# A change to a kernel

A Trainium2 kernel in Tile for eight cores. Each change is traced through the code before it is run; then its result is given, and at the end why.

## The inputs

From the reference program:

~~~python
D_MODEL = 1024
BATCH = 1
SEQ = 512
DEPTH = 2
SSD_HEADS = 16
SSD_HEAD_DIM = 64
SSD_INNER = SSD_HEADS * SSD_HEAD_DIM
SSD_GROUPS = 2
SSD_STATE = 128
SSD_CONV = 4
SSD_CHUNK = 128
SSD_CONV_CH = SSD_INNER + 2 * SSD_GROUPS * SSD_STATE
SB_HEADS = 16
SB_HEAD_DIM = 64
SB_INNER = SB_HEADS * SB_HEAD_DIM
SB_BLOCK = 128
HY_SPLITS = [SSD_INNER, SSD_INNER + SSD_CONV_CH, SSD_INNER + SSD_CONV_CH + SSD_HEADS,
             SSD_INNER + SSD_CONV_CH + SSD_HEADS + SB_INNER,
             SSD_INNER + SSD_CONV_CH + SSD_HEADS + 2 * SB_INNER]
HY_IN_COLS = SSD_INNER + SSD_CONV_CH + SSD_HEADS + 3 * SB_INNER
HY_MIX = SSD_INNER + SB_INNER
ML_HEADS = 8
ML_QK_DIM = 64
ML_V_DIM = 128
ML_QK = ML_HEADS * ML_QK_DIM
ML_V = ML_HEADS * ML_V_DIM
ML_CHUNK = 128
ML_GATE_CAP = 15.0
ML_SPLITS = [ML_QK, 2 * ML_QK, 2 * ML_QK + ML_V, 2 * ML_QK + 2 * ML_V,
             2 * ML_QK + 2 * ML_V + ML_HEADS]
ML_IN_COLS = 2 * ML_QK + 2 * ML_V + 2 * ML_HEADS
D_FF = 2816
~~~

The reference program's inputs, by name, type and shape, before any split over the cores:

~~~text
x: bfloat16 [1, 512, 1024]
norm_w: bfloat16 [2, 2, 1024]
hy_in_w: bfloat16 [1, 1024, 5648]
ssd_conv_w: bfloat16 [1, 4, 1536]
ssd_conv_b: bfloat16 [1, 1536]
ssd_dt_bias: bfloat16 [1, 16]
ssd_a_log: bfloat16 [1, 16]
ssd_d: bfloat16 [1, 16]
ssd_norm_w: bfloat16 [1, 1024]
sb_q_norm_w: bfloat16 [1, 64]
sb_k_norm_w: bfloat16 [1, 64]
hy_out_w: bfloat16 [1, 2048, 1024]
ml_in_w: bfloat16 [1, 1024, 3088]
ml_i_b: bfloat16 [1, 8]
ml_f_b: bfloat16 [1, 8]
ml_norm_w: bfloat16 [1, 1024]
ml_out_w: bfloat16 [1, 1024, 1024]
ffn_up_w: bfloat16 [2, 1024, 5632]
ffn_conv_w: bfloat16 [2, 3, 5632]
ffn_conv_b: bfloat16 [2, 5632]
ffn_down_w: bfloat16 [2, 2816, 1024]
~~~

## The kernel

This version passes the check below. Parts that the changes do not touch are left out, as marked.

~~~python
from concourse import mybir
import concourse.bass as bass
A = mybir.ActivationFunctionType
O = mybir.AluOpType
BF = mybir.dt.bfloat16
F32 = mybir.dt.float32
S8 = ("core_a", "core_b", "hbm")
NEG = -1e30
G8 = [list(range(8))]
UNITS = [[[(0, 0, 0, 256), (1, 256, 128, 128)]],
         [[(2, 0, 256, 256), (3, 256, 384, 128)], [(0, 0, 256, 256), (1, 256, 256, 256)]]]
AG = "R p f -> S p R f"
# ... lines 13 to 25 left out
def kernel(tc, ins, outs):
    nc = tc.nc
    V, P, T, SP, G = nc.vector, nc.scalar, nc.tensor, nc.sync, nc.gpsimd
    out = outs[0]
    x = ins["x"][0]
    def after(later, earlier, cls=mybir.DependencyClass.NoSync):
        tc.add_manual_dep(later.ins, earlier.ins.name, mybir.DependencyInfo(cls, mybir.DependencyReason.DATA), reason="order")
    with tc.sbuf_pool(name="cst", bufs=1) as cst, tc.sbuf_pool(name="wts", bufs=1) as wts, \
# ... lines 34 to 37 left out
        def wf():
            return wfp.tile([128, 512], F32, name="wf", tag="wf")
# ... lines 40 to 44 left out
        for H in range(2):
# ... lines 46 to 53 left out
        P.dma_start(out=pr0[0:8, :], in_=nw[0].rearrange("(k c) -> k c", k=8))
# ... lines 55 to 57 left out
        def wload(name, off, n, src, dst=None):
# ... lines 59 to 74 left out
        xown = big.tile([128, 4, 128], BF, name="xown")
# ... lines 76 to 80 left out
        def load_ffn(l):
            if l == 0:
                u = wts.tile([128, 8, 2, 352], BF, name=f"wup{l}")
            else:
                u = hyt[:].rearrange("p i f -> p (i f)")[:, 0:5632].rearrange("p (k g c) -> p k g c", k=8, g=2)
            src = ins["ffn_up_w"][l].rearrange("(k p) c -> p k c", p=128)
            r = []
            for gv in range(2):
                r.append(SP.dma_start(out=u[:, :, gv, :], in_=src[:, :, bass.ds(pid * 352 + 2816 * gv, 352)]))
            d = wts.tile([128, 8, 3, 128], BF, name=f"wdn{l}")
            ds_ = ins["ffn_down_w"][l].rearrange("(r q) c -> q r c", q=352)
            for j in range(3):
                n = 128 if j < 2 else 96
                r.append(SP.dma_start(out=d[0:n, :, j, :], in_=ds_[j * 128:j * 128 + n, :, :]))
            return u, d, r
        def load_ml():
# ... lines 97 to 99 left out
            r.append(wload("", pid * 128 + 1024, 128, mlw, dst=wvg[:, :, 0:128])[1])
            r.append(wload("", pid + 3072, 1, mlw, dst=wvg[:, :, 128:129])[1])
            r.append(wload("", pid + 3080, 1, mlw, dst=wvg[:, :, 129:130])[1])
            wqk = wts.tile([128, 8, 128], BF, name="wqk")
            r.append(wload("", pid * 64, 64, mlw, dst=wqk[:, :, 0:64])[1])
            r.append(wload("", pid * 64 + 512, 64, mlw, dst=wqk[:, :, 64:128])[1])
            wo, d = wload("wo", pid * 128 + 2048, 128, mlw)
            r.append(d)
            wml = wts.tile([128, 8, 128], BF, name="wml")
            r.append(SP.dma_start(out=wml[:], in_=ins["ml_out_w"][0].rearrange("(k p) c -> p k c", p=128)))
            return wvg, wqk, wo, wml, r
        def const(name, fill, dt, sel=None):
            c = cst.tile([128, 128], dt, name=name)
            G.memset(c[:], fill)
            if sel:
                pat, cm, op, f = sel
                G.affine_select(out=c[:], in_=c[:], pattern=[[pat, 128]], compare_op=op, fill=f, base=0, channel_multiplier=cm)
# ... lines 117 to 119 left out
        blk = cst.tile([128, 128], BF, name="blk")
        G.memset(blk[:], 0.0)
        G.memset(blk[0:64, 0:64], 1.0)
        G.memset(blk[64:128, 64:128], 1.0)
        eps = cst.tile([128, 1], F32, name="eps")
        G.memset(eps[:], 1e-6)
        mhalf = cst.tile([128, 2], F32, name="mhalf")
        G.memset(mhalf[:], -0.5)
        cw, cb = ins["ssd_conv_w"][0], ins["ssd_conv_b"]
        g4 = pida // 4
        P.dma_start(out=prc[0:4, 1:3, :], in_=cw[:, 1024:1536].rearrange("t (n g c) -> t n g c", n=2, g=2)[:, :, bass.ds(g4, 1), :].rearrange("t n o c -> t n (o c)"))
        P.dma_start(out=prc[4:5, 1:3, :], in_=cb[:, 1024:1536].rearrange("t (n g c) -> t n g c", n=2, g=2)[:, :, bass.ds(g4, 1), :].rearrange("t n o c -> t n (o c)"))
        P.dma_start(out=prc[0:4, 0, :], in_=cw[:, bass.ds(pida * 128, 128)])
        P.dma_start(out=prc[4:5, 0, :], in_=cb[:, bass.ds(pida * 128, 128)])
        for i, nm in ((0, "sb_q_norm_w"), (1, "sb_k_norm_w")):
            G.dma_start(out=pr1[i:i + 1, :].rearrange("o (h c) -> o h c", h=2), in_=ins[nm][0:1, :].unsqueeze(1).to_broadcast([1, 2, 64]))
        for i, nm in ((0, "ssd_dt_bias"), (2, "ssd_a_log"), (4, "ssd_d"), (6, "ml_i_b"), (7, "ml_f_b")):
            G.dma_start(out=hrow[:, i:i + (2 if i < 6 else 1)], in_=ins[nm][0:1, :])
        pidg = G.partition_id()
        G.dma_start(out=pr3[0:1, :], in_=ins["ssd_norm_w"][:, :])
        G.dma_start(out=pr3[1:2, :], in_=ins["ml_norm_w"][:, :])
        G.dma_start(out=pr3[2:6, :], in_=nw[:, bass.ds(pidg * 128, 128)])
        fcw, fcb = ins["ffn_conv_w"], ins["ffn_conv_b"]
        for l in range(2):
            G.dma_start(out=prf[0:6, l, :], in_=fcw[l].rearrange("t (g c) -> (t g) c", g=2)[:, bass.ds(pidg * 352, 352)])
            G.dma_start(out=prf[6:8, l, :], in_=fcb[l].rearrange("(g c) -> g c", g=2)[:, bass.ds(pidg * 352, 352)])
# ... lines 146 to 152 left out
        def params(rows, n, nm, w=128, behind=None):
            p = ps(BF, (128, 64))
            i = T.transpose(p[0:w, 0:n], rows, ident[0:n, 0:n])
            if behind is not None:
                after(i, behind)
            r = cst.tile([128, n], F32, name=nm)
# ... lines 159 to 161 left out
        def ex(name):
            return [big.tile([128, 8, 256], BF, name=f"{name}{H}") for H in range(2)]
        eSB, eSSD, eHa, eHb = ex("eSB"), ex("eSSD"), ex("eHa"), ex("eHb")
        dgt = big.tile([128, 9, 128], BF, name="dgt")
        xnb = big.tile([128, 32, 128], BF, name="xnb")
        xnT = xnb[:].rearrange("p i n -> p (i n)").rearrange("p (k f) -> p k f", k=8)
        eH = [eHa, eHb, eHa]
        eSt = [big.tile([8, 4, 256], BF, name=f"eSt{H}") for H in range(2)]
        eY = eSB
        shared = [*eSB, *eSSD, *eHa, *eHb, *eSt] + [eG[j][H] for j in range(3) for H in range(2)]
        for H in range(2):
            ss = wk.tile([128, 2], F32, name="ss")
            P.activation(eG[0][H][:].rearrange("p r f -> p (r f)")[:, 0:1024], xt[H][:, 0, :], A.Square, accum_out=ss[:, 0:1])
            V.scalar_tensor_tensor(out=eG[1][H][:].rearrange("p r f -> p (r f)")[:, 0:1024], in0=xt[H][:, 1, :], scalar=1.0, in1=xt[H][:, 1, :], op0=O.mult, op1=O.mult, accum_out=ss[:, 1:2])
            for tt in range(2):
                t = 2 * H + tt
                l1 = wk.tile([128, 1], F32, name="l1")
                P.activation(l1[:], ss[:, tt:tt + 1], A.Ln, scale=1.0 / 1024, bias=eps[:])
                rs = wk.tile([128, 1], F32, name="rs1")
                P.activation(rs[:], l1[:], A.Exp, scale=-0.5)
                xn = eHa[H][:].rearrange("p r f -> p (r f)")[:, tt * 1024:(tt + 1) * 1024]
                V.tensor_scalar(out=xn, in0=xt[H][:, tt, :], scalar1=rs[:], scalar2=None, op0=O.mult)
# ... lines 184 to 186 left out
                V.tensor_tensor(out=xnT[:, 0:5, t * 128:(t + 1) * 128], in0=p[:, 0:5, :],
                                in1=prm0[:, 0:5].unsqueeze(2).to_broadcast([128, 5, 128]), op=O.mult)
                for k in range(5, 8):
                    P.activation(xnT[:, k, t * 128:(t + 1) * 128], p[:, k, :], A.Copy, scale=prm0[:, k:k + 1])
        with tc.manual_schedule(engines={mybir.EngineType.PE, mybir.EngineType.Activation, mybir.EngineType.DVE}), \
                tc.collective(replica_groups=G8, shared_outs=[e[:] for e in shared], sems=36) as cc:
            sems = list(cc.sems)
            def bcast(dst, src, pat=AG):
# ... lines 195 to 203 stand in the diff
                P.activation(row[:], p[0:1, 0:256], A.Copy)
                bcast(eSt[H][:, slot, :], row[:], "R p f -> S (R p) f")
            def rstd(H, slot):
                p = ps()
                T.matmul(p[:, 0:256], ones[0:8, :], eSt[H][:, slot, :], start=True, stop=True)
                for tt in range(2):
                    T.matmul(p[:, 256 + tt:257 + tt], eSt[H][:, slot, tt * 128:(tt + 1) * 128], ones[0:8, 0:1], start=True, stop=True)
                r = wk.tile([128, 258], F32, name="rsf", bufs=2)
                P.activation(r[:], p[:, 0:258], A.Ln, scale=1.0 / 1024, bias=eps[:])
                P.activation(r[:], r[:], A.Exp, scale=-0.5)
                return r[:, 256:258], r[:, 0:256]
            def rstd_pool(H, slot):
                p = ps()
                for tt in range(2):
                    T.matmul(p[:, tt:tt + 1], eSt[H][:, slot, tt * 128:(tt + 1) * 128], ones[0:8, 0:1], start=True, stop=True)
                ms = wk.tile([128, 2], F32, name="ms", bufs=4)
                V.tensor_scalar(out=ms[:], in0=p[:, 0:2], scalar1=1.0 / 1024, scalar2=1e-6, op0=O.mult, op1=O.add)
                rc = wk.tile([128, 2], F32, name="rc", bufs=4)
                G.tensor_tensor(out=rc[:], in0=ms[:], in1=mhalf[:], op=O.pow)
                d = wk.tile([128, 2, 128], BF, name="rsd")
                for tt in range(2):
                    V.tensor_scalar(out=d[:, tt, :], in0=ident[:], scalar1=rc[:, tt:tt + 1], scalar2=None, op0=O.mult)
                return d
            def rstd_pool_row(d):
                p2 = ps()
                T.matmul(p2[:, 0:256], ones[:], d[:].rearrange("p t n -> p (t n)"), start=True, stop=True)
                rs = wk.tile([128, 256], BF, name="rs", bufs=2)
                P.activation(rs[:], p2[:, 0:256], A.Copy)
                return rs[:]
            def rsqrt(ap, scale, dt):
                ln = wf()
                P.activation(ln[:], ap, A.Ln, scale=scale, bias=eps[:])
                rs = wf() if dt == F32 else wb()
                i = P.activation(rs[:], ln[:], A.Exp, scale=-0.5)
# ... lines 238 to 240 left out
            qws = cst.tile([128, 1], F32, name="qws")
            V.tensor_scalar(out=qws[:], in0=prm[:, 0:1], scalar1=0.125, scalar2=None, op0=O.mult)
            diags = big.tile([128, 12, 128], BF, name="diags")
            for i in (4, 5, 6, 7, 8, 9, 10, 11, 0, 1, 2, 3):
                V.tensor_scalar(out=diags[:, i, :], in0=ident[:], scalar1=pconv[i // 4][:, i % 4:i % 4 + 1], scalar2=None, op0=O.mult)
# ... lines 246 to 253 left out
            hbf = cst.tile([128, 8], F32, name="hbf")
            aneg = cst.tile([128, 2], F32, name="aneg")
            dcol = cst.tile([128, 1], F32, name="dcol")
            v = big.tile([128, 4, 128], BF, name="v")
            dtr = wk.tile([128, 4, 2], F32, name="dtr")
            def qk_sq(p):
                sq = wb()
                P.activation(sq[:], p[:], A.Square)
                return sq
            def qk_norm(p, sq, col, nm):
                p2 = ps()
                T.matmul(p2[:], blk[:], sq[:], start=True, stop=True)
                rs, i = rsqrt(p2[:], 1.0 / 64, F32)
                o = big.tile([128, 512], BF, name=nm)
                V.scalar_tensor_tensor(out=o[:], in0=p[:], scalar=col, in1=rs[:], op0=O.mult, op1=O.mult)
                return o, i
            def v_half(hf):
# ... lines 271 to 276 left out
                V.tensor_tensor(out=dtr[:, 2 * hf:2 * hf + 2, :], in0=p[:, :, 128:130],
                                in1=hbf[:, 0:2].unsqueeze(1).to_broadcast([128, 2, 2]), op=O.add)
# ... lines 279 to 288 left out
            i_an = P.activation(aneg[:], hbf[:, 2:4], A.Exp)
            V.tensor_scalar(out=aneg[:], in0=aneg[:], scalar1=-1.0, scalar2=None, op0=O.mult)
            v_half(0)
            kT, last_nle = qk_norm(pk, sq_k, prm[:, 1:2], "kT")
            after(last_nle, i_an)
            v_half(1)
            def conv_in(w):
                p = projT(w)
                u = wk.tile([128, 515], BF, name="u")
# ... lines 298 to 300 left out
            def conv_mm(i, u):
                p2 = ps()
                for tap in range(4):
                    T.matmul(p2[:], diags[:, 4 * i + tap, :], u[:, tap:tap + 512], start=(tap == 0), stop=(tap == 3))
                return p2
            def ffn_params(l, eng):
                prmf[l] = [params(prf[:, l, j * 128:j * 128 + (128 if j < 2 else 96)], 8, f"prmf{l}{j}", 128 if j < 2 else 96) for j in range(3)]
                dgf[l] = dgt if l == 0 else xnb[:, 0:9, :]
                for j in range(3):
                    n = 128 if j < 2 else 96
                    for i in range(3):
                        eng.tensor_scalar(out=dgf[l][0:n, i * 3 + j, 0:n], in0=ident[0:n, 0:n], scalar1=prmf[l][j][0:n, 2 * i:2 * i + 1], scalar2=None, op0=O.mult)
            prmf, dgf = {}, {}
            conv = {}
            uB = conv_in(wB)
            dt_ = wk.tile([128, 4, 2], F32, name="dt_")
            sp_ins = [P.activation(dt_[:], dtr[:], A.Softplus)]
            after(sp_ins[0], last_nle)
            da = wk.tile([128, 4, 2], F32, name="da")
            V.tensor_tensor(out=da[:], in0=dt_[:], in1=aneg[:].unsqueeze(1).to_broadcast([128, 4, 2]), op=O.mult)
            pre = wk.tile([128, 4, 2], F32, name="pre")
            V.memset(pre[:, 0, :], 0.0)
            for t in range(1, 4):
                V.tensor_tensor(out=pre[:, t, :], in0=pre[:, t - 1, :], in1=da[:, t - 1, :], op=O.add)
            def cum(zp, unit, sps, fresh):
                first = fresh
                for i, off, t0, n in unit:
                    T.matmul(zp[:, off:off + n], Lneg[:], sps[i][0], start=first, stop=False, skip_group_check=True)
                    first = False
# ... lines 330 to 376 left out
            def sb_mm(H, h, ysb, ws):
                hs = slice(64 * h, 64 * h + 64)
                first = True
                for unit, w in ws:
                    for i, off, t0, n in reversed(unit):
                        c0 = t0 - 256 * H
                        T.matmul(ysb[hs, c0:c0 + n], v[:, i, hs], w[:, off:off + n], start=first, stop=True, skip_group_check=True)
                        first = False
# ... lines 385 to 390 left out
            def dt_cum():
# ... lines 392 to 395 left out
                V.tensor_scalar(out=nA[:], in0=Acol[:], scalar1=-1.0, scalar2=None, op0=O.mult)
            def dec_diag(H):
                d = wf()[:].rearrange("p (h t n) -> p h t n", h=2, t=2)
                G.tensor_tensor(out=d[:], in0=identf[:].unsqueeze(1).unsqueeze(1).to_broadcast([128, 2, 2, 128]),
                                in1=Acol[:, :, 2 * H:2 * H + 2].unsqueeze(3).to_broadcast([128, 2, 2, 128]), op=O.mult)
# ... lines 401 to 409 left out
            def dec_exp(H, row, rm, order):
                res = []
                for unit in UNITS[H]:
                    pair = []
                    for h in range(2):
                        dc = wf()
                        for i, off, t0, n in unit:
                            c0 = h * 256 + t0 - 256 * H
                            o = off
                            if t0 == i * 128:
                                last = P.activation(dc[:, off:off + 128], rm[:, c0:c0 + 128], A.Exp, bias=nA[:, h, i:i + 1])
                                for e in order:
                                    after(last, e)
                                c0, o, n = c0 + 128, off + 128, n - 128
                            if n > 0:
                                last = P.activation(dc[:, o:o + n], row[:, c0:c0 + n], A.Exp, bias=nA[:, h, i:i + 1])
                                for e in order:
                                    after(last, e)
                        pair.append(dc)
                    res.append(pair)
# ... lines 430 to 435 left out
            def ssd_m(H, ui, p, dec):
                N = sum(u[3] for u in UNITS[H][ui])
                ms = []
                for h in range(2):
                    m = wb()
                    V.tensor_tensor(out=m[:, 0:N], in0=p[:, 0:N], in1=dec[ui][h][:, 0:N], op=O.mult)
                    ms.append(m)
                return ms
            def ssd_mm(H, ui, yss, ms):
                for h in range(2):
                    hs = slice(64 * h, 64 * h + 64)
                    for idx, (i, off, t0, n) in enumerate(UNITS[H][ui]):
                        c0 = t0 - 256 * H
                        T.matmul(yss[hs, c0:c0 + n], xdt[:, i, hs], ms[h][:, off:off + n], start=(ui == 0 and idx == 0), stop=True, skip_group_check=True)
            def ssd_send(H, yss):
                cs = slice(256 * H, 256 * H + 256)
                yv = wf()
                V.scalar_tensor_tensor(out=yv[:, 0:256], in0=xsT[:, cs], scalar=dcol[:], in1=yss[:, 0:256], op0=O.mult, op1=O.add)
                V.tensor_tensor(out=yv[:, 0:256], in0=yv[:, 0:256], in1=zs[:, cs], op=O.mult)
                yb = big.tile([128, 256], BF, name=f"yssb{H}")
                V.tensor_scalar(out=yb[:], in0=yv[:, 0:256], scalar1=pc(0), scalar2=None, op0=O.mult)
# ... lines 457 to 491 left out
            ffn_params(0, V)
# ... lines 493 to 497 left out
            for i, nm in ((1, "BT"), (2, "CT"), (0, "xsT")):
                o = big.tile([128, 512], BF, name=nm)
                silu.append((o, P.activation(o[:], conv[i][:], A.Silu, bias=pconv[i][:, 4:5])))
            BT, CT, xsT = [o for o, _ in silu]
            zs = big.tile([128, 512], BF, name="zs")
            P.activation(zs[:], pz[:], A.Silu)
            P.preload_act_table_set("natural_log_exp_and_others")
# ... lines 505 to 509 left out
            xdt = big.tile([128, 4, 128], BF, name="xdt")
            V.tensor_tensor(out=xdt[:].rearrange("p t (h d) -> p t h d", h=2), in0=xp[:].rearrange("p t (h d) -> p t h d", h=2),
                            in1=dt_[:].unsqueeze(3).to_broadcast([128, 4, 2, 64]), op=O.mult)
# ... lines 513 to 515 left out
            ssd_mm(0, 0, yss, msA)
            yvA = ssd_send(0, yss)
            msB = ssd_m(1, 0, cbB, decB)
            msB1 = ssd_m(1, 1, cbB1, decB)
# ... lines 520 to 530 stand in the diff
                    T.matmul(pB[:, tt * 128:(tt + 1) * 128], xown[:, 2 * H + tt, :], ident[:], start=(tt == 0), stop=False, skip_group_check=True)
                for r in range(8):
                    T.matmul(pB[:, 0:256], why[:, 8 + r, :], eSB[H][:, r, :], start=False, stop=(r == 7), skip_group_check=True)
                return pB
            def out0_A(H, pB):
# ... lines 536 to 538 left out
                _, rs = rstd(H, 0)
                h = big.tile([128, 256], F32, name=f"hres{H}")
                tmp = wf()
                V.tensor_tensor(out=tmp[:, 0:256], in0=pA[:, 0:256], in1=rs, op=O.mult)
                V.tensor_tensor(out=h[:], in0=pB[:, 0:256], in1=tmp[:, 0:256], op=O.add)
                send_h(H, 0, 1, h, 3)
                return h
# ... lines 546 to 552 stand in the diff
                def rstd(s):
                    _, s.rs = rstd(s.H, s.slot)
                def rstd_p1(s):
                    s.d = rstd_pool(s.H, s.slot)
                def rstd_p2(s):
                    s.rs = rstd_pool_row(s.d)
                def up(s, j):
                    H, l = s.H, s.l
                    n = 128 if j < 2 else 96
                    p = ps(F32, (128, 2, 256))
# ... lines 563 to 569 stand in the diff
                    n = 128 if j < 2 else 96
                    u, pm = uf[j], prmf[l][j]
                    c = ps()
# ... lines 573 to 585 stand in the diff
                        s.pd = ps()
# ... lines 587 to 617 stand in the diff
                return h
            vx = big.tile([128, 4, 132], BF, name="vx")
            G.memset(vx[:, :, 128:129], 1.0)
            zeros = cst.tile([128, 256], F32, name="zeros")
            G.memset(zeros[:], 0.0)
# ... lines 623 to 636 stand in the diff
                    s.ts = slice(2 * H, 2 * H + 2)
                def rstd(s):
                    s.rc, s.rs = rstd(s.H, s.slot)
                def proj(s):
                    H, e, rc = s.H, s.e, s.rc
                    s.pv = p = ps(F32, (128, 2, 256))
                    for tt in range(2):
                        for k in range(8):
                            T.matmul(p[:, tt, 0:130], e[:, k, tt * 128:(tt + 1) * 128], wvg[:, k, :], start=(k == 0), stop=(k == 7))
                    s.gt = gt = wk.tile([128, 2, 2], F32, name="gt")
                    for tt in range(2):
                        V.scalar_tensor_tensor(out=gt[:, tt, :], in0=p[:, tt, 128:130], scalar=rc[:, tt:tt + 1], in1=hbf[:, 6:8], op0=O.mult, op1=O.add)
                    for tt in range(2):
                        s.first = P.activation(vx[:, 2 * H + tt, 0:128], p[:, tt, 0:128], A.Copy, scale=rc[:, tt:tt + 1])
                def gates(s):
                    gt = s.gt
                    V.tensor_scalar(out=gt[:], in0=gt[:], scalar1=500.0, scalar2=None, op0=O.min)
                    mact(gt[:], gt[:], A.Exp, scale=2.0 / 15.0)
                    V.tensor_scalar(out=gt[:], in0=gt[:], scalar1=1.0, scalar2=None, op0=O.add)
                    V.reciprocal(gt[:], gt[:])
                    s.cap = cap = wk.tile([128, 2, 2], F32, name="cap")
                    V.tensor_scalar(out=cap[:], in0=gt[:], scalar1=-30.0, scalar2=15.0, op0=O.mult, op1=O.add)
                    s.lf = lf = wk.tile([128, 2], F32, name="lf")
                    mact(lf[:], cap[:, :, 1], A.Exp, scale=-1.0)
                    mact(lf[:], lf[:], A.Ln, bias=1.0)
                def qko(s):
                    H, e = s.H, s.e
                    p = ps()
                    for k in range(8):
                        T.matmul(p[:, 0:256], wqk[:, k, :], e[:, k, :], start=(k == 0), stop=(k == 7))
# ... lines 667 to 679 stand in the diff
                    mact(g_, g_, A.Exp, scale=-1.0)
                def c1(s):
                    H, lf, ts = s.H, s.lf, s.ts
                    pre = wk.tile([128, 3], F32, name="prel")
                    if H == 0:
                        V.memset(pre[:, 0:1], 0.0)
                    else:
                        V.tensor_copy(pre[:, 0:1], carry["sum"])
                    for tt in range(2):
                        V.tensor_tensor(out=pre[:, tt + 1:tt + 2], in0=pre[:, tt:tt + 1], in1=lf[:, tt:tt + 1], op=O.add)
                    carry["sum"] = pre[:, 2:3]
                    pb = ps()
                    T.matmul(pb[:, 0:2], U[:], lf[:], start=True, stop=False)
                    T.matmul(pb[:, 0:2], onesf[:], pre[:, 0:2], start=False, stop=True)
                    s.nB = nB = wk.tile([128, 2], F32, name="nB")
                    V.tensor_copy(nB[:], pb[:, 0:2])
                    V.tensor_tensor(out=ucol[:, ts], in0=s.cap[:, :, 0], in1=nB[:], op=O.add)
# ... lines 697 to 702 stand in the diff
                    H = s.H
                    s.Mrow = Mrow = big.tile([128, 256], F32, name=f"Mrow{H}")
                    V.tensor_tensor_scan(out=Mrow[:], data0=s.ur[:, 0:256], data1=zeros[:], initial=(0.0 if H == 0 else carry["M"]), op0=O.max, op1=O.max)
                    carry["M"] = Mrow[:, 255:256]
                    md = wf()[:, 0:256].rearrange("p (t n) -> p t n", t=2)
                    V.tensor_tensor(out=md, in0=Mrow[:].rearrange("p (t n) -> p t n", t=2),
                                    in1=maskA[:].unsqueeze(1).to_broadcast([128, 2, 128]), op=O.subtract)
# ... lines 710 to 715 stand in the diff
                        for i, off, t0, n in unit:
                            c0 = t0 - 256 * H
                            o = off
                            if t0 == i * 128:
                                mact(dc[:, off:off + 128], md[:, c0 // 128, :], A.Exp, scale=-1.0, bias=ucol[:, i:i + 1])
                                c0, o, n = c0 + 128, off + 128, n - 128
# ... lines 722 to 729 stand in the diff
                    s.sws = {}
                    for ui, unit in enumerate(UNITS[H]):
                        N = sum(u[3] for u in unit)
                        p = ps()
                        for i, off, t0, n in unit:
                            c0 = t0 - 256 * H
                            T.matmul(p[:, off:off + n], mk[:, i * 128:(i + 1) * 128], s.mq[:, c0:c0 + n], start=True, stop=True)
                        m = wb()
                        V.tensor_tensor(out=m[:, 0:N], in0=p[:, 0:N], in1=s.decs[ui][:, 0:N], op=O.mult)
                        for i, off, t0, n in unit:
                            s.sws[i] = (m, off, t0)
                def nm(s):
                    H = s.H
                    num = ps(F32, (128, 2, 256))
                    for tt in range(2):
                        t = 2 * H + tt
                        for i in range(t + 1):
                            m, off, t0 = s.sws[i]
                            c = off + t * 128 - t0
                            T.matmul(num[:, tt, 0:129], m[:, c:c + 128], vx[:, i, 0:129], start=(i == 0), stop=(i == t))
                    ssn = wk.tile([128, 2], F32, name="ssn")
                    den = wk.tile([128, 2], F32, name="den")
                    mact(den[:], num[:, :, 128], A.Abs)
                    for tt in range(2):
                        jk = wk.tile([128, 128], BF, name="jk")
                        mact(jk[:], num[:, tt, 0:128], A.Square, accum_out=ssn[:, tt:tt + 1])
                    V.tensor_tensor(out=den[:], in0=den[:], in1=s.emt[:], op=O.max)
                    V.reciprocal(den[:], den[:])
# ... lines 758 to 765 stand in the diff
                def tr(s):
                    p = ps(BF, (128, 256))
                    for tt in range(2):
                        T.transpose(p[:, tt * 128:(tt + 1) * 128], s.hm[:, tt, :], ident[:])
                    ym = big.tile([128, 256], BF, name=f"ym{s.H}")
                    V.scalar_tensor_tensor(out=ym[:], in0=p[:], scalar=pc(1), in1=s.og[:, 0:256], op0=O.mult, op1=O.mult)
                    bcast(eY[s.H][:], ym[:])
            def out1(H):
                p = ps()
# ... lines 775 to 781 stand in the diff
            pBA = out0_B(0)
            stats(0, 0, yvA)
            yss = ps()
            ssd_mm(1, 0, yss, msB)
            ssd_mm(1, 1, yss, msB1)
            yvB = ssd_send(1, yss)
            pBB = out0_B(1)
            stats(1, 0, yvB)
            h0[0] = out0_A(0, pBA)
# ... lines 791 to 829 stand in the diff
                for tt in range(2):
                    T.transpose(p[:, tt * 128:(tt + 1) * 128], h3[:, tt * 128:(tt + 1) * 128], ident[:])
                ob = big.tile([128, 2, 128], BF, name=f"ob{H}")
                V.tensor_copy(ob[:].rearrange("p t c -> p (t c)"), p[:])
                dst = eO[H][:].rearrange("p r f -> p (r f)").rearrange("p (t r c) -> p t r c", t=2, r=8)
# ... lines 835 to 838 stand in the diff
~~~

## The check

Each version is built for the chip and then run in the instruction-level simulator with its race detector on. The run must end, and the outputs must be finite and agree with the reference within bounds. A version can fail by a data race, a semaphore race, a deadlock, NaN or inf, wrong values, a read of memory that it has not written, or a refusal by the build. The simulator fills memory that was never written with NaN and refuses most reads of bytes that still belong to an earlier tile. Tile gives a tile its slot at its first write; tiles of one tag take their slots in the order in which the code first writes them, while other ready work may be reordered; a deadlock over slots is found when the kernel is built.

## Change 1, to the kernel above

~~~diff
--- before.py
+++ after.py
@@ -195,9 +195,13 @@
                 s = sems.pop(0)
                 cc.remote_dma_broadcast_einops(dst, src, remote_sem=s, repeat=pat)
                 cc.wait_inc(s, 16, acquire=[dst])
-            def stats(H, slot, src):
+            def stats_sq(src):
                 sq = wb()
                 P.activation(sq[:, 0:256], src, A.Square)
+                return sq
+            def stats(H, slot, src):
+                stats_row(H, slot, stats_sq(src))
+            def stats_row(H, slot, sq):
                 p = ps()
                 T.matmul(p[0:1, 0:256], ones[:, 0:1], sq[:, 0:256], start=True, stop=True)
                 row = wk.tile([1, 256], BF, name="row")
@@ -520,11 +524,13 @@
             wup0, wdn0, ffn0_loads = load_ffn(0)
             wvg, wqk, wo, wml, ml_loads = load_ml()
             wup, wdn = [wup0], [wdn0]
-            def send_h(H, idx, slot, h, ncol):
+            def send_h1(H, idx, h, ncol):
                 hb_ = wb()
                 V.tensor_scalar(out=hb_[:, 0:256], in0=h[:], scalar1=pc(ncol), scalar2=None, op0=O.mult)
                 bcast(eH[idx][H][:], hb_[:, 0:256])
-                stats(H, slot, h[:])
+                return stats_sq(h[:])
+            def send_h(H, idx, slot, h, ncol):
+                stats_row(H, slot, send_h1(H, idx, h, ncol))
             def out0_B(H):
                 pB = ps()
                 for tt in range(2):
@@ -546,7 +552,7 @@
             uf = [big.tile([128, 2, 514], BF, name=f"uf{j}") for j in range(3)]
             for j in range(3):
                 V.memset(uf[j][:, :, 0:2], 0.0)
-            last_silu = [None]
+            prmh = []
             class Ffn:
                 def __init__(s, H, l, idx, slot):
                     s.H, s.l, s.e, s.slot, s.p, s.pd = H, l, eH[idx][H], slot, {}, None
@@ -563,7 +569,12 @@
                     for gv in range(2):
                         for k in range(8):
                             T.matmul(p[0:n, gv, :], wup[l][:, k, gv, j * 128:j * 128 + n], s.e[:, k, :], start=(k == 0), stop=(k == 7))
-                    u = uf[j]
+                    s.p[j] = p
+                    if l == 0:
+                        s.ev(j)
+                def ev(s, j):
+                    H, u, p = s.H, uf[j], s.p[j]
+                    n = 128 if j < 2 else 96
                     V.tensor_tensor(out=u[0:n, :, 2 + 256 * H:258 + 256 * H], in0=p[0:n], in1=s.rs[0:n, :].unsqueeze(1).to_broadcast([n, 2, 256]), op=O.mult)
                 def cv(s, j):
                     H, l = s.H, s.l
@@ -573,13 +584,19 @@
                     for tap in range(3):
                         T.matmul(c[0:n, 0:256], dgf[l][0:n, tap * 3 + j, 0:n], u[0:n, 0, 256 * H + tap:256 * H + tap + 256], start=(tap == 0), stop=(tap == 2))
                     vv = wf()[0:n, 0:256]
-                    V.tensor_scalar(out=vv, in0=u[0:n, 1, 256 * H:256 * H + 256], scalar1=pm[0:n, 1:2], scalar2=pm[0:n, 7:8], op0=O.mult, op1=O.add)
+                    pv = pm if l == 0 else prmh[j]
+                    P.activation(vv, u[0:n, 1, 256 * H:256 * H + 256], A.Identity, scale=pv[0:n, 1:2], bias=pv[0:n, 7:8])
                     for tap in (1, 2):
-                        V.scalar_tensor_tensor(out=vv, in0=u[0:n, 1, 256 * H + tap:256 * H + tap + 256], scalar=pm[0:n, 2 * tap + 1:2 * tap + 2], in1=vv, op0=O.mult, op1=O.add)
-                    sg = wf()
-                    last_silu[0] = P.activation(sg[0:n, 0:256], c[0:n, 0:256], A.Silu, bias=pm[0:n, 6:7])
+                        V.scalar_tensor_tensor(out=vv, in0=u[0:n, 1, 256 * H + tap:256 * H + tap + 256], scalar=pv[0:n, 2 * tap + 1:2 * tap + 2], in1=vv, op0=O.mult, op1=O.add)
+                    sg = wf()[0:n, 0:256]
                     gb = wb()
-                    V.tensor_tensor(out=gb[0:n, 0:256], in0=vv, in1=sg[0:n, 0:256], op=O.mult)
+                    if l == 0:
+                        P.activation(sg, c[0:n, 0:256], A.Silu, bias=pm[0:n, 6:7])
+                        V.tensor_tensor(out=gb[0:n, 0:256], in0=vv, in1=sg, op=O.mult)
+                    else:
+                        P.activation(sg, c[0:n, 0:256], A.Tanh, scale=0.5, bias=pv[0:n, 6:7])
+                        V.scalar_tensor_tensor(out=vv, in0=c[0:n, 0:256], scalar=pm[0:n, 6:7], in1=vv, op0=O.add, op1=O.mult)
+                        V.scalar_tensor_tensor(out=gb[0:n, 0:256], in0=sg, scalar=1.0, in1=vv, op0=O.add, op1=O.mult)
                     bcast(eG[j][H][0:n], gb[0:n, 0:256])
                 def down(s, j):
                     if s.pd is None:
@@ -587,31 +604,6 @@
                     n = 128 if j < 2 else 96
                     for r in range(8):
                         T.matmul(s.pd[:, 0:256], wdn[s.l][0:n, r, j, :], eG[j][s.H][0:n, r, :], start=(j == 0 and r == 0), stop=(j == 2 and r == 7))
-            def ffn(l, idx, slot, fin, mid=None):
-                a, b = Ffn(0, l, idx, slot), Ffn(1, l, idx, slot)
-                a.rstd()
-                a.up(0)
-                a.up(1)
-                a.cv(0)
-                a.up(2)
-                b.rstd_p1()
-                a.cv(1)
-                b.rstd_p2()
-                b.up(0)
-                a.cv(2)
-                b.up(1)
-                b.cv(0)
-                b.up(2)
-                b.cv(1)
-                a.down(0)
-                a.down(1)
-                b.cv(2)
-                a.down(2)
-                fin(0, a.pd)
-                b.down(0)
-                b.down(1)
-                b.down(2)
-                fin(1, b.pd)
             def add_res(H, p, old, nm, dt=F32):
                 h = big.tile([128, 256], dt, name=f"{nm}{H}")
                 V.tensor_tensor(out=h[:], in0=p[:, 0:256], in1=old[:], op=O.add)
@@ -623,14 +615,7 @@
             mk = big.tile([64, 512], BF, name="mk")
             ucol = big.tile([128, 4], F32, name="ucol")
             carry = {}
-            ml_act = [None]
-            def mact(*a, **k):
-                i = P.activation(*a, **k)
-                if ml_act[0] is not None:
-                    after(i, ml_act[0])
-                ml_last[0] = i
-                return i
-            ml_last = [None]
+            mact = P.activation
             class Ml:
                 def __init__(s, H, slot):
                     s.H, s.slot, s.e = H, slot, eH[1][H]
@@ -667,13 +652,19 @@
                     s.mq = mq = wk.tile([64, 256], BF, name="mq")
                     V.scalar_tensor_tensor(out=mq[:], in0=p[0:64, 0:256], scalar=0.125, in1=s.rs[0:64, :], op0=O.mult, op1=O.mult)
                     V.tensor_tensor(out=mk[:, 256 * H:256 * H + 256], in0=p[64:128, 0:256], in1=s.rs[64:128, :], op=O.mult)
+                def ol(s):
+                    H, e = s.H, s.e
                     po = ps()
                     for k in range(8):
                         T.matmul(po[:, 0:256], wo[:, k, :], e[:, k, :], start=(k == 0), stop=(k == 7))
-                    s.og = wf()
+                    s.og = big.tile([128, 256], F32, name=f"og{H}")
                     V.tensor_tensor(out=s.og[:, 0:256], in0=po[:, 0:256], in1=s.rs, op=O.mult)
                 def ogate(s):
                     g_ = s.og[:, 0:256]
+                    if s.H == 1:
+                        mact(g_, g_, A.Tanh, scale=0.5)
+                        V.tensor_scalar(out=g_, in0=g_, scalar1=1.0, scalar2=0.5, op0=O.add, op1=O.mult)
+                        return
                     mact(g_, g_, A.Exp, scale=-1.0)
                     V.tensor_scalar(out=g_, in0=g_, scalar1=1e18, scalar2=None, op0=O.min)
                     mact(g_, g_, A.Ln, bias=1.0)
@@ -697,6 +688,9 @@
                     d = wf()[:, 0:256].rearrange("p (t n) -> p t n", t=2)
                     V.tensor_tensor(out=d, in0=identf[:].unsqueeze(1).to_broadcast([128, 2, 128]),
                                     in1=ucol[:, ts].unsqueeze(2).to_broadcast([128, 2, 128]), op=O.mult)
+                    s.ud = d
+                def c1b(s):
+                    d = s.ud
                     s.ur = ps()
                     T.matmul(s.ur[:, 0:256], onesf[:], d.rearrange("p t n -> p (t n)"), start=True, stop=True)
                 def c2(s):
@@ -710,6 +704,11 @@
                     pm = ps()
                     for tt in range(2):
                         T.matmul(pm[:, tt:tt + 1], Mrow[0:1, tt * 128:(tt + 1) * 128], onesf[0:1, 0:1], start=True, stop=True)
+                    s.emt = emt = wk.tile([128, 2], F32, name="emt")
+                    V.tensor_tensor(out=emt[:], in0=s.nB[:], in1=pm[:, 0:2], op=O.subtract)
+                    s.md = md
+                def c2b(s):
+                    H, md, Mrow, emt = s.H, s.md, s.Mrow, s.emt
                     s.decs = []
                     for unit in UNITS[H]:
                         dc = wf()
@@ -722,8 +721,6 @@
                             if n > 0:
                                 mact(dc[:, o:o + n], Mrow[:, c0:c0 + n], A.Exp, scale=-1.0, bias=ucol[:, i:i + 1])
                         s.decs.append(dc)
-                    s.emt = emt = wk.tile([128, 2], F32, name="emt")
-                    V.tensor_tensor(out=emt[:], in0=s.nB[:], in1=pm[:, 0:2], op=O.subtract)
                     mact(emt[:], emt[:], A.Exp)
                 def sc(s):
                     H = s.H
@@ -758,8 +755,12 @@
                     r2 = wk.tile([128, 2], F32, name="r2")
                     V.tensor_tensor(out=r2[:], in0=den[:], in1=den[:], op=O.mult)
                     V.tensor_tensor(out=r2[:], in0=r2[:], in1=ssn[:], op=O.mult)
-                    mact(r2[:], r2[:], A.Ln, scale=1.0 / 128, bias=eps[:])
-                    mact(r2[:], r2[:], A.Exp, scale=-0.5)
+                    if H == 0:
+                        mact(r2[:], r2[:], A.Ln, scale=1.0 / 128, bias=eps[:])
+                        mact(r2[:], r2[:], A.Exp, scale=-0.5)
+                    else:
+                        V.tensor_scalar(out=r2[:], in0=r2[:], scalar1=1.0 / 128, scalar2=1e-6, op0=O.mult, op1=O.add)
+                        G.tensor_tensor(out=r2[:], in0=r2[:], in1=mhalf[:], op=O.pow)
                     V.tensor_tensor(out=r2[:], in0=r2[:], in1=den[:], op=O.mult)
                     s.hm = hm = wk.tile([128, 2, 128], BF, name="hm")
                     V.tensor_tensor(out=hm[:], in0=num[:, :, 0:128], in1=r2[:].unsqueeze(2).to_broadcast([128, 2, 128]), op=O.mult)
@@ -775,7 +776,7 @@
                 for r in range(8):
                     T.matmul(p[:, 0:256], wml[:, r, :], eY[H][:, r, :], start=(r == 0), stop=(r == 7))
                 h2[H] = add_res(H, p, h1[H], "h2")
-                send_h(H, 2, 3, h2[H], 5)
+                return send_h1(H, 2, h2[H], 5)
             o4 = out[0].rearrange("(t p) c -> p t c", p=128)
             eO = eSSD
             h0, h1, h2 = {}, {}, {}
@@ -791,39 +792,7 @@
             h0[1] = out0_A(1, pBB)
             def fin0(H, p):
                 h1[H] = add_res(H, p, h0[H], "h1")
-                send_h(H, 1, 2, h1[H], 4)
-            ffn(0, 0, 1, fin0)
-            ml_act[0] = P.preload_act_table_set("natural_log_exp_and_others")
-            after(ml_act[0], last_silu[0])
-            a, b = Ml(0, 2), Ml(1, 2)
-            a.rstd()
-            a.proj()
-            wup1, wdn1, ffn1_loads = load_ffn(1)
-            for d in ffn1_loads:
-                after(d, a.first, mybir.DependencyClass.Sync)
-            wup.append(wup1)
-            wdn.append(wdn1)
-            a.gates()
-            a.qko()
-            a.c1()
-            b.rstd()
-            b.proj()
-            a.c2()
-            b.gates()
-            a.sc()
-            b.qko()
-            b.c1()
-            a.ogate()
-            a.nm()
-            b.c2()
-            a.tr()
-            b.sc()
-            b.ogate()
-            b.nm()
-            out1(0)
-            b.tr()
-            ffn_params(1, V)
-            out1(1)
+                return send_h1(H, 1, h1[H], 4)
             def fin1(H, p):
                 h3 = add_res(H, p, h2[H], "h3", BF)
                 p = ps(BF, (128, 256))
@@ -835,4 +804,103 @@
                 bcast(dst, ob[:], "R p t c -> S p t R c")
                 for tt in range(2):
                     (SP if tt == 0 else P).dma_start(out=o4[:, 2 * H + tt, :], in_=dst[:, tt, :, :].rearrange("p r c -> p (r c)"))
-            ffn(1, 2, 3, fin1)
+            a, b = Ffn(0, 0, 0, 1), Ffn(1, 0, 0, 1)
+            ma, mb = Ml(0, 2), Ml(1, 2)
+            a.rstd()
+            a.up(0)
+            a.up(1)
+            a.cv(0)
+            a.up(2)
+            b.rstd_p1()
+            a.cv(1)
+            b.rstd_p2()
+            b.up(0)
+            a.cv(2)
+            b.up(1)
+            b.cv(0)
+            a.down(0)
+            a.down(1)
+            b.up(2)
+            b.cv(1)
+            a.down(2)
+            sq = fin0(0, a.pd)
+            b.cv(2)
+            P.preload_act_table_set("natural_log_exp_and_others")
+            b.down(0)
+            stats_row(0, 2, sq)
+            ma.rstd()
+            ma.proj()
+            wup1, wdn1, ffn1_loads = load_ffn(1)
+            for d in ffn1_loads:
+                after(d, ma.first, mybir.DependencyClass.Sync)
+            wup.append(wup1)
+            wdn.append(wdn1)
+            ma.qko()
+            ma.gates()
+            b.down(1)
+            ma.c1()
+            b.down(2)
+            ma.c1b()
+            sq = fin0(1, b.pd)
+            ma.ol()
+            ma.c2()
+            stats_row(1, 2, sq)
+            ma.c2b()
+            ma.ogate()
+            ma.sc()
+            ma.nm()
+            mb.rstd()
+            mb.proj()
+            ma.tr()
+            mb.qko()
+            mb.gates()
+            P.preload_act_table_set("exp_and_others")
+            ffn_params(1, V)
+            for j in range(3):
+                r = cst.tile([128, 8], F32, name=f"prmh{j}")
+                V.tensor_scalar(out=r[:], in0=prmf[1][j][:], scalar1=0.5, scalar2=None, op0=O.mult)
+                prmh.append(r)
+            mb.c1()
+            mb.ol()
+            mb.c1b()
+            sq = out1(0)
+            mb.c2()
+            stats_row(0, 3, sq)
+            mb.c2b()
+            mb.ogate()
+            mb.sc()
+            a, b = Ffn(0, 1, 2, 3), Ffn(1, 1, 2, 3)
+            mb.nm()
+            a.rstd_p1()
+            a.up(0)
+            mb.tr()
+            a.rstd_p2()
+            a.up(1)
+            a.ev(0)
+            a.cv(0)
+            a.up(2)
+            a.ev(1)
+            a.cv(1)
+            sq = out1(1)
+            a.ev(2)
+            a.cv(2)
+            stats_row(1, 3, sq)
+            a.down(0)
+            b.rstd_p1()
+            a.down(1)
+            b.rstd_p2()
+            a.down(2)
+            b.up(0)
+            b.ev(0)
+            fin1(0, a.pd)
+            b.up(1)
+            b.ev(1)
+            b.cv(0)
+            b.up(2)
+            b.ev(2)
+            b.cv(1)
+            b.down(0)
+            b.cv(2)
+            b.down(1)
+            b.down(2)
+            fin1(1, b.pd)
~~~

### Trace

1. Hunks in order.
- `stats` splits into `stats_sq` (a `wb` tile) and `stats_row` (PSUM tile, `row`, one semaphore).
- `send_h` splits into `send_h1` and `stats_row`.
- `last_silu` goes and the list `prmh` appears.
- `up` keeps its PSUM tile in `s.p[j]`. `ev` does the evacuation into `uf[j]`, called by `up` only at l == 0.
- `cv` uses ScalarE Identity for the first tap, and at l == 1 Tanh with `prmh`.
- `ffn` is removed, and `mact` becomes `P.activation`.
- `qko` splits into `qko` and `ol`, with `og` moving from `wf` to a `big` tile. `ogate` uses Tanh for H == 1.
- `c1` splits at the broadcast matmul (`s.ud`, `c1b`); `c2` splits at the exponentials (`c2b`).
- `nm` uses GpSimd pow for H == 1.
- `out1` and `fin0` return the square tile.
- The tail becomes one interleaved schedule, with `exp_and_others` preloaded and three `prmh{j}` tiles made in `cst`.

2. Does the number of semaphores change? Each old `send_h` made one `bcast` of h and one of the row. `send_h1` plus `stats_row` makes the same two. The calls `stats_row(0, 2)`, `(1, 2)`, `(0, 3)`, `(1, 3)` pair with `fin0(0)`, `fin0(1)`, `out1(0)`, `out1(1)`. The pops from `sems` stay equal in number.

3. Does any wait precede its send in program order? `ma.rstd` reads eSt[0] slot 2 after `stats_row(0, 2, sq)`. `mb.rstd` follows `stats_row(1, 2, sq)`. `out1(0)` follows `ma.tr`, and `out1(1)` follows `mb.tr`. `a.rstd_p1` of layer 1 follows `stats_row(0, 3, sq)`, and `b.rstd_p1` follows `stats_row(1, 3, sq)`. Every `down(j)` follows its `cv(j)`: in layer 0, `b.cv(2)` stands before `b.down(2)`; in layer 1, `b.down(0)` comes after `b.cv(0)`. No cross-core cycle appears.

4. Are remote buffers overwritten while a peer still reads them? `eH[2]` is `eHa`, last read by layer 0's `up`. `out1(0)` sends into `eHa[0]` only after reading `eY[0]` from all peers. A peer's `ma.tr` transposes come after its `a.up(2)` matmuls in the TensorE stream, and the Trainium skill's TensorE page states that matmuls complete in program order. The same holds for `eHa[1]` with `mb.tr` and `b.up(2)`. Layer 1's `bcast(eG[j][0][0:n], ...)` waits, through `a.up(j)`, for every peer's `out1(0)`, which follows that peer's `a.down(2)` and `b.down(2)`. These are ordered.

5. Can slots deadlock? In `rsf` (bufs=2), `a.rstd`, `ma.rstd` and `mb.rstd` take tiles in turn. Layer 0's `a` tile is dead after `a.up(2)`, and `ma`'s after `ma.ol()`, both before `mb.rstd()`. In `rs` (bufs=2), the three tiles are b of layer 0, a of layer 1 and b of layer 1. The first is dead at `b.up(2)` of layer 0. For `wb`, a `sq` lives across one `cv(2)`: `hb_`, `sq` and `gb` make three. The code already holds `msB` and `msB1`, four at once, while `stats(0, 0, yvA)` takes a fifth. For `wf`, `ud` lives to `c1b`, `md` to `c2b` and two `decs` to `sc`; `dec_exp` earlier holds four for `decB`. For PSUM, layer 1's `up(1)` with `up(0)` pending is two tiles, plus one transient in `mb.tr` or `rstd_pool_row`. Nothing blocks on itself.

6. Which activation table is active? After `P.preload_act_table_set("exp_and_others")` come Exp, Tanh, Abs, Square, Copy and Identity. `mb.nm` has no Ln, since H == 1 takes the `G.tensor_tensor` pow, and layer 1 uses `rstd_p1` and `rstd_p2` throughout. `mb.gates`, the last Ln, stands before the preload. The ScalarE page puts tanh in that set and cheap functions in every set. Activation is under `manual_schedule`, so the listed order holds.

7. Is the Tanh algebra right? With halved parameters `vv` is v/2. Then `(c + b) * vv` is z·v/2, and `(tanh(z/2) + 1)` times that is silu(z)·v. The Tanh bias is `pv[0:n, 6:7]`, half of b, with scale 0.5. For `ogate`, (tanh(x/2)+1)·0.5 is the sigmoid. The values agree.

8. Are the new operands legal? `G.tensor_tensor(out=r2[:], in0=r2[:], in1=mhalf[:], op=O.pow)` is SBUF F32 [128, 2], with no PSUM. `scalar_tensor_tensor` with `in0=c` has one PSUM tensor input, and `vv` and `sg` are in SBUF. `emt` is written in `c2` before `c2b` reads it. `s.rs` is set before every `ev`: layer 1 calls `a.rstd_p2()` before `a.ev(0)`.

9. Who writes the bytes that the `prmh` loop reads? The line is `V.tensor_scalar(out=r[:], in0=prmf[1][j][:], scalar1=0.5, ...)`, over all 128 partitions for j = 0, 1, 2. `prmf[l]` comes from `params(prf[:, l, ...], 8, f"prmf{l}{j}", 128 if j < 2 else 96)`. For j = 2, w is 96 and the transpose writes only `p[0:w, 0:n]`, rows 0 to 95. The destination is `r = cst.tile([128, n], F32, name=nm)`, 128 rows. The copy into it is in left-out lines 159 to 161. The only source bytes that the transpose supplies are rows 0 to 95; a copy of all 128 rows would itself read PSUM rows this tile never wrote, in a version that passes. So rows 96 to 127 of `prmf12` have no visible writer.

10. Did an earlier line read those rows? `ffn_params` uses `prmf[l][j][0:n, ...]` with n = 96, and `cv` uses `pm[0:n, ...]`. The loop with `[:]` is the first reader of rows 96 to 127. `prmf12` is allocated once in `cst`, so the tile's bytes come from no previous slot holder under that name. The result `prmh2[96:128]` is never used, since `cv` slices `pv[0:n]`. The output would therefore not carry the NaN, but the read itself reaches unwritten memory, which the check counts as a failure.

11. Space: `og0` and `og1` add 2 KiB per partition and `prmh` 96 bytes. The total cannot be formed from the printed lines.

12. Weighing. Ordering, slots, semaphores and algebra close. One place does not: the full-height read of `prmf[1][2]`, deterministic on every schedule, with 32 rows that no printed line writes. A hidden fill of those rows in the left-out lines would clear it. A report as NaN on the way is the second possibility. The forecast is a read of never-written memory at the third trip of the `prmh` loop.

Verdict before the run: it reads memory that it has not written, or goes out of bounds (chance of passing: 30 in 100).

### Result

The version read memory that it had not written, or went out of bounds.

~~~text
concourse.bass_interp.WorkerFailure: Worker process crashed during simulation: 1 (exit code 1), 3 (exit code 1), 4 (exit code 1), 5 (exit code 1), 6 (exit code 1), 7 (exit code 1), 8 (exit code 1)
Worker 1 raised RuntimeError: Attempt to read data for sbuf tensor prmf12_1389 (id: 220) accessed memory that's partially uninitialized
(The other workers' errors are in this exception's `raised`, and on stderr.)
~~~

## Trying a fix

Steps 9 and 10 found this fault: the tensor named in the message, prmf12_1389 (id 220), is the tile `prmf12`, layer 1's j = 2 parameters of width 96, read with `[:]` by the `prmh` loop. The repair is to bound that read to the written rows 0 to 95.

~~~diff
--- before.py
+++ after.py
@@ -859,5 +859,6 @@
             for j in range(3):
                 r = cst.tile([128, 8], F32, name=f"prmh{j}")
-                V.tensor_scalar(out=r[:], in0=prmf[1][j][:], scalar1=0.5, scalar2=None, op0=O.mult)
+                n = 128 if j < 2 else 96
+                V.tensor_scalar(out=r[0:n, :], in0=prmf[1][j][0:n, :], scalar1=0.5, scalar2=None, op0=O.mult)
                 prmh.append(r)
             mb.c1()
~~~

The loop now reads and writes rows 0 to 95 for j = 2, and `cv` slices `pv[0:n]` with the same n, so rows 96 to 127 of `prmh2` are neither written nor read. No tile, count or byte is added. The run stopped before most of layer 1, so a race or a wrong value in the interleaved tail may have stayed hidden; the trace found none there, which leaves passing likely. Chance of passing: 84 in 100.

The patched version passed the check.

The run confirms that bounding the third trip to the written rows removes the refused read; the patched version was not run on a chip. The patch cures the fault, adds no order and gives up nothing: `cv` uses the same rows of `prmh` as before. The pass does not prove each hunk of the change by itself. The printed code shows no other such read to mend.

## Why change 1 failed

The stated check decides the case: every byte that a `tensor_scalar` reads must have been written, even where its result is never used. Before the change, `ffn_params` and `cv` cut each parameter tile to `[0:n]`, which kept their reads inside the rows that the transpose supplies.

A chip would not be harmed by the values, since each partition is scaled separately and `cv` reads `prmh` only as `pv[0:n, ...]`.

The trace in hindsight. The forecast was right, and by the real cause, which steps 9 and 10 found. The result settles step 9's open doubt about the left-out copy: it does not fill the tile. It also settles step 12's two alternatives, a hidden fill and a NaN on the way.

Step 5 is false in "two tiles, plus one transient in `mb.tr` or `rstd_pool_row`". Before `a.cv(0)`, `a.up(0)` and `a.up(1)` hold two tiles, but `mb.tr()` and `a.rstd_p2()` both stand before `a.up(1)` in the code, where only `a.up(0)`'s is pending.

The slot counts of step 5 and the space of step 11 rest on pool sizes in left-out lines; the patched version, which passed, has the same slots and space.

To carry over. When a change adds a whole-tile operation on a tile that earlier code always sliced to a shorter last block, compare the rows its producer writes with the rows the new operand names.
